# A change to a kernel

A Trainium2 kernel in raw Bass for eight cores. Each change is traced through the code before it is run; then its result is given, and at the end why.

## The inputs

From the reference program:

~~~python
D_MODEL = 1024
BATCH = 16
SEQ = 256
DEPTH = 1
DEC_BATCH = 4
DEC_SEQ = 1024
PAST_LEN = 256
GRID_W = 64
HEAD_DIM = 64
N_Q_HEADS = 8
N_KV_HEADS = 2
GQA_GROUP = N_Q_HEADS // N_KV_HEADS
Q_W = N_Q_HEADS * HEAD_DIM
KV_W = N_KV_HEADS * HEAD_DIM
LRU_W = 512
LRU_BLOCKS = 8
LRU_BW = LRU_W // LRU_BLOCKS
LRU_C = 8.0
CONV_W = 4
MIX_W = Q_W + LRU_W
IN_W = Q_W + 2 * KV_W + 2 * LRU_W
D_FF = 4 * D_MODEL
WINDOW = 128
BLK = 128
ROT_HALF = HEAD_DIM // 2
N_FREQ = ROT_HALF // 2
ROPE_THETA = 10000.0
NORM_EPS = 1e-6
NEG_INF = -1e30
def setup_inputs(seed: int = 0) -> dict:
    key = jax.random.key(seed)
    ks = jax.random.split(key, 32)
    n = jax.random.normal
    f32 = jnp.float32
    u = jax.random.uniform(ks[20], (DEPTH, 2, LRU_W), f32, minval=0.9, maxval=0.999)
    s = u ** (1.0 / LRU_C)
    lam = jnp.log(s) - jnp.log1p(-s)
    return {
        "x_prompt": n(ks[0], (BATCH, SEQ, D_MODEL), f32),
        "x_sample": n(ks[1], (DEC_BATCH, DEC_SEQ, D_MODEL), f32),
        "c": n(ks[2], (DEC_BATCH, D_MODEL), f32),
        "cache_k": n(ks[3], (DEC_BATCH, DEPTH, PAST_LEN, N_KV_HEADS, HEAD_DIM), f32),
        "cache_v": n(ks[4], (DEC_BATCH, DEPTH, PAST_LEN, N_KV_HEADS, HEAD_DIM), f32),
        "state_lru": n(ks[5], (DEC_BATCH, DEPTH, 2, LRU_W), f32),
        "c_ctx": n(ks[6], (D_MODEL,), f32),
        "mod_w": n(ks[7], (DEPTH, D_MODEL, 6 * D_MODEL), f32) * (0.5 * D_MODEL ** -0.5),
        "mod_b": n(ks[8], (DEPTH, 6 * D_MODEL), f32) * 0.02,
        "g_pre_mix": 1.0 + 0.05 * n(ks[9], (DEPTH, D_MODEL), f32),
        "g_post_mix": 1.0 + 0.05 * n(ks[10], (DEPTH, D_MODEL), f32),
        "g_pre_mlp": 1.0 + 0.05 * n(ks[11], (DEPTH, D_MODEL), f32),
        "g_post_mlp": 1.0 + 0.05 * n(ks[12], (DEPTH, D_MODEL), f32),
        "w_in": n(ks[13], (DEPTH, D_MODEL, IN_W), f32) * D_MODEL ** -0.5,
        "w_out": n(ks[14], (DEPTH, MIX_W, D_MODEL), f32) * MIX_W ** -0.5,
        "attn_sink": 0.5 * n(ks[15], (DEPTH, N_Q_HEADS), f32),
        "conv_w": n(ks[16], (DEPTH, CONV_W, LRU_W), f32) * CONV_W ** -0.5,
        "conv_b": 0.02 * n(ks[17], (DEPTH, LRU_W), f32),
        "lru_w_r": n(ks[18], (DEPTH, 2, LRU_BLOCKS, LRU_BW, LRU_BW), f32) * LRU_BW ** -0.5,
        "lru_b_r": 0.02 * n(ks[19], (DEPTH, 2, LRU_W), f32),
        "lru_w_i": n(ks[21], (DEPTH, 2, LRU_BLOCKS, LRU_BW, LRU_BW), f32) * LRU_BW ** -0.5,
        "lru_b_i": 0.02 * n(ks[22], (DEPTH, 2, LRU_W), f32),
        "lru_lam": lam,
        "mlp_w_up": n(ks[23], (DEPTH, D_MODEL, D_FF), f32) * D_MODEL ** -0.5,
        "mlp_w_down": n(ks[24], (DEPTH, D_FF, D_MODEL), f32) * D_FF ** -0.5,
    }
~~~

## The kernel

This version passes the check below. Parts that the changes do not touch are left out, as marked.

~~~python
import numpy as np
from contextlib import ExitStack
import concourse.bass as bass
import concourse.mybir as mybir
from concourse.bass_utils import run_bass_kernel_spmd
F32 = mybir.dt.float32
BF16 = mybir.dt.bfloat16
AF = mybir.ActivationFunctionType
ALU = mybir.AluOpType
D = 1024
NT = 1024
NTT = 8
DFF = 4096
V_CONVW = 0
V_CONVB = 16
V_BR = 20
V_BI = 28
V_LAM = 36
V_H0 = 44
V_FLAG = 52
V_CTXB = 53
V_C1 = 54
V_MB = 64
V_GP = 80
V_MB2 = 88
V_GM = 104
NVEC = 112
V_HC1 = 112
V_HBR = 120
V_HBI = 128
NVEC2 = 136
MOD_BUF = [0, 1, 2, 3, 4, 5, 6, 7, 5, 6, 7, 5]
MODW_USE = [1, 1, 1, 1, 1, 1, 1, 1, 2, 2, 2, 3]
MB_IDX = {4: 0, 5: 1, 10: 2, 11: 3}
UNITS = []
# ... lines 36 to 41 left out
NU = len(UNITS)
GROUP = [[k for k, u in enumerate(UNITS) if u[0] == m] for m in range(16)]
LAST = [GROUP[2 * i + 1][-1] for i in range(8)]
NPT = 18
PV_AT = {LAST[m // 2] + 2 + 4 * (m % 2) + c: (m, c) for m in range(16) for c in range(4)}
NORM_AT = {LAST[m // 2] + 7 + 4 * (m % 2): m for m in range(16)}
MIXT_AT = {LAST[i] + 13: i for i in range(8)}
MIXC_AT = {LAST[i] + 14: i for i in range(8)}
NSTEP = NU + 15
LRU_AT = {"lx0": -24, "lx1": -22, "edges": -20, "conv0": -19, "tap0": -17, "tap1": -15, "tap2": -13, "xcb": -12,
          "gate0": 0, "gate1": 2, "a0": 4, "a1": 5, "gate2": 5, "a2": 6, "gate3": 7, "sqrt": 9, "ux": 10, "u": 12, "scan0": 14, "scan1": 16, "sum": 17}
STEPS = [[] for _ in range(NSTEP)]
for _what, _off in LRU_AT.items():
    for _c in range(1 if _off >= 0 else 2, 4):
        STEPS[20 * (_c - 1) + 4 + _off].append((_what, _c))
MOD_AT = {2: 4, 4: 5, 20: 6, 26: 7, 34: 8, 40: 9, 48: 10, 54: 11}
PRE = [("lx", n) for n in range(4)] + [("rp", j) for j in range(5)] + [("kv", t) for t in range(8)] + [("gate", n) for n in range(8)]
for _m in range(8):
    PRE.append(("lg", _m))
    if _m < 5:
        PRE.append(("rp", 5 + _m))
GEN = []
# ... lines 64 to 69 left out
    if _t in MOD_AT:
        GEN.append(("mod", MOD_AT[_t]))
S_BANK = [0, 1, 2, 5]
BANK = {use: k % 8 for k, use in enumerate(PRE)}
BANK.update({use: 6 + k % 2 for k, use in enumerate(GEN)})
BEFORE = {b: a for a, b in zip(PRE, PRE[8:])}
BEFORE.update({b: a for a, b in zip(GEN, GEN[2:])})
UPS = [(cc, th) for th in range(2) for cc in range(12)] + [(4 * pc + cc, th) for pc in range(3, 8) for th in range(2) for cc in range(4)]
def build():
    nc = bass.Bass("TRN2", target_bir_lowering=False)
    def din(name, shape, dt=F32):
        return nc.dram_tensor(name, list(shape), dt, kind="ExternalInput").ap()
    def dout(name, shape, dt=F32):
        return nc.dram_tensor(name, list(shape), dt, kind="ExternalOutput").ap()
    x_d = din("x_p", [128, 8 * D])
# ... lines 85 to 90 left out
    wlx_d = din("w_lx_p", [128, 8 * 512])
# ... lines 92 to 105 left out
    nk_d = dout("new_k", [NT, 128])
    nv_d = dout("new_v", [NT, 128])
    nst_d = dout("new_state_t", [32, 128])
    x1s_d = nc.dram_tensor("x1_scratch", [NT, D], F32).ap()
    cv_src = cv_d.rearrange("(b p) n -> p b n", p=128)
    with ExitStack() as stack:
        def sb(name, shape, dt):
            return stack.enter_context(nc.sbuf_tensor(name, list(shape), dt))
        def sem(name):
            return stack.enter_context(nc.semaphore(name))
        def sems(name, n):
            return [sem("%s%d" % (name, i)) for i in range(n)]
        XA = sb("XA", [128, 16384], F32)
        XB = sb("XB", [128, 16384], F32)
        RC = sb("RC", [128, 8, 1024], BF16)
        RD = sb("RD", [128, 8, 1024], BF16)
        RF = sb("RF", [128, 4, 1024], F32)
        STG = sb("STG", [128, 4, 1024], F32)
        HB = sb("HB", [128, 2, 1024], BF16)
# ... lines 125 to 127 left out
        vecs = sb("vecs_s", [128, NVEC2], F32)
# ... lines 129 to 132 left out
        modc = sb("modc", [128, 24], F32)
# ... lines 134 to 136 left out
        DEN = sb("den", [128, 2, 4], F32)
        RI = sb("ri", [128, 2, 4], F32)
        FS = sb("FS", [128, 32], F32)
        PS = [stack.enter_context(nc.psum_tensor("ps%d" % i, [128, 1024], F32)) for i in range(4)]
        def bank(b):
            return PS[b // 2][:, (b % 2) * 512:(b % 2) * 512 + 512]
        def carve(region, off_b, nbytes, dt, pattern=None, **kw):
            ap = region[:, off_b // 4:(off_b + nbytes) // 4]
            if dt != F32:
                ap = ap.bitcast(dt)
            if pattern:
                ap = ap.rearrange(pattern, **kw)
            return ap
        wlx = carve(XA, 0, 8192, BF16, "p (k n) -> p k n", k=8)
        wlg = carve(XA, 8192, 8192, BF16, "p (k n) -> p k n", k=8)
        wq = carve(XA, 16384, 8192, BF16, "p (k n) -> p k n", k=8)
        wkv = carve(XA, 24576, 4096, BF16, "p (k n) -> p k n", k=8)
# ... lines 154 to 158 left out
        MBR = [MBR0[:, :], carve(XA, 63488, 2048, F32)]
        actT = XA[:, :].bitcast(BF16).rearrange("p (c n) -> p c n", c=32)
        LXB = [carve(XB, i * 4160, 4144, F32, "p (s n) -> p s n", s=4) for i in range(2)]
        XC = [carve(XB, 8320, 4096, F32), STG[:, 3, :]]
        XCB = [carve(XB, 12416, 2048, BF16), HB[:, 0, :]]
# ... lines 164 to 166 left out
        HS = [carve(XB, 26752 + i * 4096, 4096, F32) for i in range(2)]
        GLG = carve(XB, 34944, 8192, BF16, "p (c n) -> p c n", c=4)
        kT = carve(XB, 43136, 2560, BF16)
        V = carve(XB, 45696, 2600, BF16, "p (b g n) -> p b g n", b=10, g=2)
        KVS = [carve(XB, 48320 + 1024 * t, 1024, F32) for t in range(8)]
        RPC = [carve(XB, 56512 + 4096 * i, 2048, F32) for i in range(2)] + [carve(XA, 28672, 2048, F32)]
        RPS = [carve(XB, 58560 + 4096 * i, 2048, F32) for i in range(2)] + [carve(XA, 30720, 2048, F32)]
        PT = [carve(XB, 56512 + 1024 * i, 1024, BF16) for i in range(8)] + [carve(XA, 59904 + 1024 * i, 1024, BF16) for i in range(2)]
        PT += [RF[:, 1 + i // 4, :].bitcast(BF16)[:, (i % 4) * 512:(i % 4) * 512 + 512] for i in range(8)]
        wdn = XB[:, :].bitcast(BF16).rearrange("p (c n) -> p c n", c=32)
        RDH = [RD[:, 4 * i:4 * i + 4, :].rearrange("p a n -> p (a n)") for i in range(2)]
# ... lines 178 to 180 left out
        MODW = [carve(XB, i * 8192, 8192, BF16) for i in range(4)] + [RDH[0], A32, A48, carve(XB, 48320, 8192, BF16)]
        hT = RC
        h2T = RC
        mixT = RD
        XS = [STG[:, i, :] for i in range(4)] + [RF[:, i, :] for i in range(4)]
        WUP = [A48, A32, STG23, RDH[0], RDH[1], STG23, RDH[0], RDH[1]]
# ... lines 187 to 189 left out
        ET = [carve(XA, 40960 + 4096 * t, 4096, F32) for t in range(2)]
        XN = [STG[:, 0, :], STG[:, 1, :], RF[:, 1, :], RF[:, 2, :]] + [carve(XB, 34944 + 4096 * i, 4096, F32) for i in range(3)] + [RF[:, 1, :]]
        RL = [STG[:, i // 2, (i % 2) * 512:(i % 2) * 512 + 512] for i in range(4)]
        EJ = carve(XA, 57344, 2048, BF16)
        EJ2 = HB[:, 0, :]
        MIXS = [HB[:, 1, 512 * i:512 * i + 512] for i in range(2)]
        FST = HB[:, 1, :].bitcast(F32)[0:32, 0:128]
        fl = vecs[:, V_FLAG:V_FLAG + 1]
        def vcol(n):
            return vecs[:, n:n + 1]
        d_vecs, d_cvs, d_ident, d_identf, d_sinks, d_rope = (sem(n) for n in ("d_vecs", "d_cvs", "d_ident", "d_identf", "d_sinks", "d_rope"))
        d_masks, d_gatew, d_wkv, d_wq, d_wlx, d_wlg, d_wout, d_cv, d_ck = (sem(n) for n in ("d_masks", "d_gatew", "d_wkv", "d_wq", "d_wlx", "d_wlg", "d_wout", "d_cv", "d_ck"))
        d_modw, d_gb, d_mbr = sems("d_modw", 8), sem("d_gb"), sems("d_mbr", 2)
        d_xa, d_kvo, d_xe, d_x1s = sems("d_xa", 2), sem("d_kvo"), sems("d_xe", 2), sems("d_x1s", 8)
        d_wup, d_wdn, d_xg, d_y = sems("d_wup", 8), sem("d_wdn"), sems("d_xg", 2), sems("d_y", 2)
        d_nst = sem("d_nst")
        silu_ok, silub_ok, gemc_ok, modc_ok, gemv_ok, modadd, mod_ok = (sem(n) for n in ("silu_ok", "silub_ok", "gemc_ok", "modc_ok", "gemv_ok", "modadd", "mod_ok"))
        lam_ok, vec_ok, sinke_ok, vones_ok, ckt_ok, kctx_ok = (sem(n) for n in ("lam_ok", "vec_ok", "sinke_ok", "vones_ok", "ckt_ok", "kctx_ok"))
        a_sq, a_ln, a_rstd, a_xs, a_tr, a_hTa, a_hTd = (sem(n) for n in ("a_sq", "a_ln", "a_rstd", "a_xs", "a_tr", "a_hTa", "a_hTd"))
        kv_mm, kv_cp, v_cp, rp_mm, rp_rd, rp_s, rp_out, lg_mm, glg_ok = (sem(n) for n in ("kv_mm", "kv_cp", "v_cp", "rp_mm", "rp_rd", "rp_s", "rp_out", "lg_mm", "glg_ok"))
        s_ok, p_ok, pv_ok, den_ok, rec_ok, mixa_ok, mixt_ok, mixc_ok = (sem(n) for n in ("s_ok", "p_ok", "pv_ok", "den_ok", "rec_ok", "mixa_ok", "mixt_ok", "mixc_ok"))
        lx_mm, lx_cp, lx_edge, conv0, conv, xcb_ok, gate_mm, tanh_ok, aexp, a2_ok, sqrt_ok, usx_ok, u_ok, hs_ok, fs_ok, hsum, mixl_ok, lx_edge2 = (
            sem(n) for n in ("lx_mm", "lx_cp", "lx_edge", "conv0", "conv", "xcb_ok", "gate_mm", "tanh_ok", "aexp", "a2_ok", "sqrt_ok", "usx_ok", "u_ok", "hs_ok", "fs_ok", "hsum", "mixl_ok", "lx_edge2"))
# ... lines 213 to 215 left out
        f_mm, f_relu, f_act, g_mm, g_half, g_sq, g_sq0, g_ln, g_rstd, g_tmp, g_y = (sem(n) for n in ("f_mm", "f_relu", "f_act", "g_mm", "g_half", "g_sq", "g_sq0", "g_ln", "g_rstd", "g_tmp", "g_y"))
        def pe_gemc(pe, n):
            pe.wait_ge(d_modw[n], 16)
            wt = MODW[n].rearrange("p (k n) -> p k n", k=8)
            for j in range(4):
                for k in range(8):
                    ins = pe.matmul(bank(7)[:, 4 * n + j:4 * n + j + 1], lhsT=wt[:, k, j * 128:(j + 1) * 128], rhs=siluT[:, k:k + 1], start=k == 0, stop=k == 7)
            ins.then_inc(gemc_ok, 1)
        def pe_gemv(pe, n, b):
            pe.wait_ge(d_modw[MOD_BUF[n]], 16 * MODW_USE[n])
            wt = MODW[MOD_BUF[n]].rearrange("p (k n) -> p k n", k=8)
            for k in range(8):
                ins = pe.matmul(bank(b), lhsT=siluB[:, k, :], rhs=wt[:, k, :], start=k == 0, stop=k == 7)
            ins.then_inc(gemv_ok, 1)
        def pe_gemc2(pe, n, b):
            pe.wait_ge(d_modw[MOD_BUF[n]], 16 * MODW_USE[n])
            wt = MODW[MOD_BUF[n]].rearrange("p (k n) -> p k n", k=8)
            for j in range(4):
                for k in range(8):
                    ins = pe.matmul(bank(b)[:, j:j + 1], lhsT=wt[:, k, j * 128:(j + 1) * 128], rhs=siluT[:, k:k + 1], start=k == 0, stop=k == 7)
            ins.then_inc(gemv_ok, 1)
        def pe_before(pe, use):
            before = BEFORE.get(use)
            if before is None:
                return
            kind, n = before
            if kind == "lx":
                pe.wait_ge(lx_cp, n + 1)
            elif kind == "gate":
                pe.wait_ge(tanh_ok, n + 1)
            elif kind == "mod":
                pe.wait_ge(modadd, n - 3)
            elif kind == "rp":
                pe.wait_ge(rp_rd, 2 * n + 2)
            elif kind == "lg":
                pe.wait_ge(glg_ok, n + 1)
            elif kind == "kv":
                pe.wait_ge(kv_cp, n + 1)
        def pe_xT(pe, q):
            g, k = q // 8, q % 8
            if k == 0:
                pe.wait_ge(a_xs, 4 * g + 4)
            if q >= 7:
                done = q - 7
                pe.wait_ge(a_hTd if done % 2 else a_hTa, done // 2 + 1)
            for t in range(4):
                ins = pe.transpose(out=bank(q % 7)[:, t * 128:(t + 1) * 128], in_=XS[4 * g + t][:, k * 128:(k + 1) * 128], identity=identf[:])
            ins.then_inc(a_tr, 1)
        def pe_proj(pe, out, wt, col, th, done):
            for k in range(8):
                ins = pe.matmul(out, lhsT=wt[:, k, col:col + 128], rhs=hT[:, k, th * 512:(th + 1) * 512], start=k == 0, stop=k == 7)
            ins.then_inc(done, 1)
        def pe_rp(pe, j):
            th, jj = j // 5, j % 5
            b = BANK[("rp", j)]
            pe_before(pe, ("rp", j))
            if jj == 0:
                pe_proj(pe, bank(b), wkv, 0, th, rp_mm)
            else:
                pe_proj(pe, bank(b), wq, (jj - 1) * 128, th, rp_mm)
        def pe_lx(pe, c, th):
            pe_before(pe, ("lx", 2 * c + th))
            pe_proj(pe, bank(BANK[("lx", 2 * c + th)]), wlx, c * 128, th, lx_mm)
        def pe_lg(pe, m):
            pe_before(pe, ("lg", m))
            pe_proj(pe, bank(BANK[("lg", m)]), wlg, (m // 2) * 128, m % 2, lg_mm)
        def pe_gates(pe, c, r):
            gi, th = r // 2, r % 2
            if r == 0:
                pe.wait_ge(xcb_ok, c + 1)
            for dd in range(2):
                use = ("gate", 8 * c + 2 * r + dd)
                pe_before(pe, use)
                pe.matmul(bank(BANK[use]), lhsT=gatew[:, (gi * 2 + dd) * 4 + c, :], rhs=XCB[c % 2][:, th * 512:(th + 1) * 512], start=True, stop=True).then_inc(gate_mm, 1)
        def pe_S(pe, k):
            if k >= 4:
# ... lines 292 to 303 left out
        def pe_PV(pe, m, c):
            i, g = m // 2, m % 2
            if c == 0:
                pe.wait_ge(p_ok, GROUP[m][-1] + 1)
                if m >= 2:
                    pe.wait_ge(mixa_ok, m - 1)
                if m >= 3 and g == 1:
                    pe.wait_ge(mixc_ok, i)
            for k in GROUP[m]:
                vb = UNITS[k][1] // 128
                ins = pe.matmul(bank(3 + g)[:, c * 65:c * 65 + 65], lhsT=PT[k % NPT][:, c * 128:(c + 1) * 128], rhs=V[:, vb, g, :], start=k == GROUP[m][0], stop=k == GROUP[m][-1])
            ins.then_inc(pv_ok, 1)
        def pe_mixT(pe, i):
            pe.wait_ge(mixa_ok, 2 * i + 2)
            bb = bank(4).bitcast(BF16)
            for c in range(4):
                ins = pe.transpose(out=bb[:, c * 128:(c + 1) * 128], in_=MIXS[i % 2][:, c * 128:(c + 1) * 128], identity=ident[:])
            ins.then_inc(mixt_ok, 1)
        def pe_out(pe, t):
            if t >= 2:
                pe.wait_ge(e_tmp, t - 1)
            for hf in range(2):
                for c in range(8):
                    ins = pe.matmul(PS[t % 2][:, hf * 512:(hf + 1) * 512], lhsT=mixT[:, c, t * 128:(t + 1) * 128], rhs=wout[:, c, hf * 512:(hf + 1) * 512], start=c == 0, stop=c == 7)
            ins.then_inc(e_mm, 1)
        def pe_xnT(pe, q):
            g, k = q // 8, q % 8
            if k == 0:
                pe.wait_ge(e_xn, 4 * g + 4)
            if q >= 4:
                done = q - 4
                pe.wait_ge(e_hD if done % 2 else e_hA, done // 2 + 1)
            for t in range(4):
                ins = pe.transpose(out=bank(4 + q % 4)[:, t * 128:(t + 1) * 128], in_=XN[4 * g + t][:, k * 128:(k + 1) * 128], identity=identf[:])
            ins.then_inc(e_tr, 1)
        def tensor_program(pe):
            pe.wait_ge(d_ck, 16)
            pe.wait_ge(d_identf, 16)
            for j in range(2):
                pe.transpose(out=bank(7)[:, j * 128:j * 128 + 128], in_=ckst[:, j * 128:(j + 1) * 128], identity=identf[:]).then_inc(ckt_ok, 1)
            for q in range(7):
                pe_xT(pe, q)
            pe.wait_ge(silu_ok, 1)
            pe.wait_ge(kctx_ok, 2)
            for n in range(4):
                pe_gemc(pe, n)
            for q in range(7, 16):
                pe_xT(pe, q)
            pe.wait_ge(a_hTa, 8)
            pe.wait_ge(a_hTd, 8)
            pe.wait_ge(d_wlx, 16)
            for n in range(4):
                pe_lx(pe, n // 2, n % 2)
            pe.wait_ge(d_wkv, 16)
            pe.wait_ge(d_wq, 16)
            for j in range(5):
                pe_rp(pe, j)
            for t in range(NTT):
# ... lines 362 to 364 left out
                ins.then_inc(kv_mm, 1)
            pe.wait_ge(d_gatew, 16)
            for r in range(4):
                pe_gates(pe, 0, r)
            pe.wait_ge(d_wlg, 16)
            for m in range(8):
                pe_lg(pe, m)
                if m < 5:
                    pe_rp(pe, 5 + m)
            pe.wait_ge(d_ident, 16)
            pe.wait_ge(d_masks, 16)
            pe.wait_ge(glg_ok, 8)
            pe.wait_ge(rp_out, 10)
            pe.wait_ge(silub_ok, 8)
            pe.wait_ge(v_cp, 8)
            pe.wait_ge(kv_cp, 8)
            pe.wait_ge(d_cv, 32)
            pe.wait_ge(vones_ok, 1)
            pe_S(pe, 0)
# ... lines 384 to 459 left out
        def act_exp(act, k):
            m, col, slot, ctx = UNITS[k]
            act.wait_ge(s_ok, k + 1)
            if k >= NPT:
                act.wait_ge(pv_ok, 4 * (UNITS[k - NPT][0] + 1))
            act.activation(out=PT[k % NPT], in_=bank(S_BANK[k % 4]), func=AF.Exp, scale=0.125, bias=vcol(V_CTXB) if ctx else 0.0).then_inc(p_ok, 1)
        def act_mixc(act, i):
            act.wait_ge(mixt_ok, i + 1)
            act.activation(out=mixT[:, 0:4, i * 128:(i + 1) * 128], in_=bank(4).bitcast(BF16)[:, 0:512].rearrange("p (c n) -> p c n", c=4), func=AF.Copy).then_inc(mixc_ok, 1)
        def act_lxcp(act, c, th):
            act.wait_ge(lx_mm, 2 * c + th + 1)
            if c >= 2:
                act.wait_ge(conv, 3 * (c - 1))
            act.activation(out=LXB[c % 2][:, 2 * th:2 * th + 2, 2:258], in_=bank(BANK[("lx", 2 * c + th)]).rearrange("p (s n) -> p s n", s=2), func=AF.Copy).then_inc(lx_cp, 1)
        def act_xcb(act, c):
            act.wait_ge(conv, 3 * c + 3)
            act.activation(out=XCB[c % 2], in_=XC[c % 2], func=AF.Copy).then_inc(xcb_ok, 1)
# ... lines 477 to 499 left out
        def act_sq(act, t):
            c = 16 + 2 * t
            act.wait_ge(e_mm, t + 1)
            act.activation(out=EJ, in_=PS[t % 2][:, :], func=AF.Square, accum_out=stat[:, c:c + 1]).then_inc(e_sq, 1)
            act.wait_ge(e_sq, t + 1)
            act.activation(out=stat[:, c + 1:c + 2], in_=stat[:, c:c + 1], func=AF.Ln, scale=1.0 / D, bias=1e-6).then_inc(e_ln, 1)
            act.wait_ge(e_ln, t + 1)
            act.activation(out=stat[:, c + 1:c + 2], in_=stat[:, c + 1:c + 2], func=AF.Exp, scale=-0.5).then_inc(e_rstd, 1)
        def act_h2(act, q):
            g, k = q // 8, q % 8
            act.wait_ge(e_tr, q + 1)
            act.wait_ge(mod_ok, 6)
            act.activation(out=h2T[:, k, g * 512:(g + 1) * 512], in_=bank(4 + q % 4), func=AF.Identity, scale=modc2[:, 8 + k:9 + k], bias=modc2[:, k:k + 1]).then_inc(e_hA, 1)
        def scalar_program(act):
# ... lines 514 to 518 left out
            act.wait_ge(d_vecs, 16)
            act.activation(out=vecs[:, V_C1:V_C1 + 8], in_=vecs[:, V_LAM:V_LAM + 8], func=AF.Exp, scale=-1.0).then_inc(lam_ok, 1)
            act.wait_ge(lam_ok, 1)
            act.activation(out=vecs[:, V_C1:V_C1 + 8], in_=vecs[:, V_C1:V_C1 + 8], func=AF.Ln, bias=1.0).then_inc(lam_ok, 1)
            act.wait_ge(ckt_ok, 2)
            for j in range(2):
                act.activation(out=kT[:, 1024 + j * 128:1152 + j * 128], in_=bank(7)[:, j * 128:j * 128 + 128], func=AF.Copy).then_inc(kctx_ok, 1)
            for t in range(NTT):
                act.wait_ge(d_xa[t // 4], 16)
                if t >= 1:
                    act.wait_ge(a_sq, t)
                act.activation(out=HB[:, 1, :], in_=XS[t], func=AF.Square, accum_out=stat[:, 2 * t:2 * t + 1]).then_inc(a_sq, 1)
                act.wait_ge(a_sq, t + 1)
                act.activation(out=stat[:, 2 * t + 1:2 * t + 2], in_=stat[:, 2 * t:2 * t + 1], func=AF.Ln, scale=1.0 / D, bias=1e-6).then_inc(a_ln, 1)
                act.wait_ge(a_ln, t + 1)
                act.activation(out=stat[:, 2 * t + 1:2 * t + 2], in_=stat[:, 2 * t + 1:2 * t + 2], func=AF.Exp, scale=-0.5).then_inc(a_rstd, 1)
            act.wait_ge(modc_ok, 3)
            for q in range(0, 16, 2):
                g, k = q // 8, q % 8
                act.wait_ge(a_tr, q + 1)
                act.activation(out=hT[:, k, g * 512:(g + 1) * 512], in_=bank(q % 7), func=AF.Identity, scale=modc[:, 8 + k:9 + k], bias=modc[:, k:k + 1]).then_inc(a_hTa, 1)
            act.wait_ge(gemc_ok, 4)
            act.wait_ge(vec_ok, 2)
            for n in range(4):
# ... lines 543 to 545 left out
            for t in range(NTT):
                act.wait_ge(kv_mm, t + 1)
                act.activation(out=V[:, t, :, 0:64], in_=bank(BANK[("kv", t)])[:, 128:256].rearrange("p (g n) -> p g n", g=2), func=AF.Copy).then_inc(v_cp, 1)
                act.activation(out=KVS[t], in_=bank(BANK[("kv", t)])[:, 0:256], func=AF.Copy).then_inc(kv_cp, 1)
            for r in range(4):
                act_lru(act, 0, r)
# ... lines 552 to 554 left out
            for m in range(8):
                act.wait_ge(lg_mm, m + 1)
                act.activation(out=GLG[:, m // 2, (m % 2) * 512:(m % 2) * 512 + 512], in_=bank(BANK[("lg", m)]), func=AF.Gelu).then_inc(glg_ok, 1)
            act.wait_ge(d_sinks, 16)
            act.activation(out=sinks[:], in_=sinks[:], func=AF.Exp).then_inc(sinke_ok, 1)
# ... lines 560 to 641 left out
        def dve_norm(dve, m):
            i, g = m // 2, m % 2
            o = bank(3 + g)[:, 0:260].rearrange("p (j n) -> p j n", j=4)
            dve.wait_ge(pv_ok, 4 * m + 4)
            dve.tensor_tensor(out=DEN[:, g, :].unsqueeze(2), in0=o[:, :, 64:65], in1=sinks[:, 4 * g:4 * g + 4].unsqueeze(2), op=ALU.add).then_inc(den_ok, 1)
            dve.wait_ge(den_ok, m + 1)
            dve.reciprocal(out=RI[:, g, :], in_=DEN[:, g, :]).then_inc(rec_ok, 1)
            dve.wait_ge(rec_ok, m + 1)
            if i >= 2:
                dve.wait_ge(mixt_ok, i - 1)
            dve.tensor_tensor(out=MIXS[i % 2].rearrange("p (j n) -> p j n", j=4)[:, :, g * 64:(g + 1) * 64], in0=o[:, :, 0:64],
                              in1=RI[:, g, :].unsqueeze(2).broadcast_to([128, 4, 64]), op=ALU.mult).then_inc(mixa_ok, 1)
        def dve_rope(dve, j):
            th = j // 5
            b = BANK[("rp", j)]
            dve.wait_ge(rp_mm, j + 1)
            if j >= 3:
                dve.wait_ge(rp_out, j - 2)
            m = j % 3
            dve.stream_shuffle(out=RPS[m], in_=bank(b), mask=[(lane + 16) % 32 for lane in range(32)]).then_inc(rp_rd, 1)
            dve.tensor_tensor(out=RPC[m], in0=bank(b), in1=ropeC[:, th * 512:(th + 1) * 512], op=ALU.mult).then_inc(rp_rd, 1)
        def dve_edges(dve, c):
            lxb = LXB[c % 2]
            dve.wait_ge(lx_cp, 2 * c + 2)
            dve.memset(lxb[:, 0:1, 0:2], 0.0)
            dve.memset(lxb[:, 3:4, 258:259], 0.0)
            dve.tensor_scalar(out=lxb[:, 1:4, 0:2], in0=lxb[:, 0:3, 256:258], scalar1=fl, scalar2=None, op0=ALU.mult)
            dve.tensor_scalar(out=lxb[:, 0:3, 258:259], in0=lxb[:, 1:4, 2:3], scalar1=fl, scalar2=None, op0=ALU.mult).then_inc(lx_edge, 1)
        def dve_conv(dve, c, n):
            j = (0, 1, 3)[n]
            xc3 = XC[c % 2].rearrange("p (s n) -> p s n", s=4)
            if n == 0:
                dve.wait_ge(conv0, c + 1)
                dve.wait_ge(lx_edge, c + 1)
            else:
                dve.wait_ge(conv, 3 * c + n)
            dve.scalar_tensor_tensor(out=xc3, in0=LXB[c % 2][:, :, j:j + 256], scalar=vcol(V_CONVW + j * 4 + c), in1=xc3, op0=ALU.mult, op1=ALU.add).then_inc(conv, 1)
# ... lines 679 to 711 left out
        def dve_x1(dve, t):
            xt, tmp = X1[t], ET[t % 2]
            dve.wait_ge(e_rstd, t + 1)
            if t >= 2:
                dve.wait_ge(e_x1, t - 1)
            dve.scalar_tensor_tensor(out=tmp, in0=PS[t % 2][:, :], scalar=stat[:, 17 + 2 * t:18 + 2 * t], in1=gg1, op0=ALU.mult, op1=ALU.mult).then_inc(e_tmp, 1)
            dve.wait_ge(d_xe[t // 4], 16)
            dve.wait_ge(e_tmp, t + 1)
            dve.tensor_tensor(out=xt, in0=xt, in1=tmp, op=ALU.add).then_inc(e_x1, 1)
        def dve_xn(dve, t):
            dve.wait_ge(e_rstd2, t + 1)
            if t == 7:
                dve.wait_ge(e_tr, 8)
            dve.tensor_scalar(out=XN[t], in0=X1[t], scalar1=stat[:, 33 + 2 * t:34 + 2 * t], scalar2=None, op0=ALU.mult).then_inc(e_xn, 1)
        def dve_h2(dve, q):
            g, k = q // 8, q % 8
            dve.wait_ge(e_tr, q + 1)
            dve.tensor_scalar(out=h2T[:, k, g * 512:(g + 1) * 512], in0=bank(4 + q % 4), scalar1=modc2[:, 8 + k:9 + k], scalar2=modc2[:, k:k + 1], op0=ALU.mult, op1=ALU.add).then_inc(e_hD, 1)
        def vector_program(dve):
            dve.memset(V[:, :, :, 64:65].rearrange("p b g n -> p (b g) n"), 1.0).then_inc(vones_ok, 1)
            for t in range(NTT):
                dve.wait_ge(a_rstd, t + 1)
                dve.tensor_scalar(out=XS[t], in0=XS[t], scalar1=stat[:, 2 * t + 1:2 * t + 2], scalar2=None, op0=ALU.mult).then_inc(a_xs, 1)
            dve.wait_ge(lam_ok, 2)
            dve.tensor_scalar(out=vecs[:, V_HC1:V_HC1 + 8], in0=vecs[:, V_C1:V_C1 + 8], scalar1=-4.0, scalar2=None, op0=ALU.mult).then_inc(vec_ok, 1)
            dve.tensor_scalar(out=vecs[:, V_HBR:V_HBR + 16], in0=vecs[:, V_BR:V_BR + 16], scalar1=0.5, scalar2=None, op0=ALU.mult).then_inc(vec_ok, 1)
            dve.wait_ge(gemc_ok, 4)
            dve.tensor_tensor(out=modc[:, 0:8], in0=bank(7)[:, 0:8], in1=vecs[:, V_MB:V_MB + 8], op=ALU.add).then_inc(modc_ok, 1)
            dve.tensor_tensor(out=modc[:, 16:24], in0=bank(7)[:, 8:16], in1=vecs[:, V_MB + 8:V_MB + 16], op=ALU.add).then_inc(modc_ok, 1)
            dve.wait_ge(modc_ok, 2)
            dve.scalar_tensor_tensor(out=modc[:, 8:16], in0=modc[:, 16:24], scalar=1.0, in1=vecs[:, V_GP:V_GP + 8], op0=ALU.add, op1=ALU.mult).then_inc(modc_ok, 1)
            dve.wait_ge(modc_ok, 3)
            for q in range(1, 16, 2):
                g, k = q // 8, q % 8
                dve.wait_ge(a_tr, q + 1)
                dve.tensor_scalar(out=hT[:, k, g * 512:(g + 1) * 512], in0=bank(q % 7), scalar1=modc[:, 8 + k:9 + k], scalar2=modc[:, k:k + 1], op0=ALU.mult, op1=ALU.add).then_inc(a_hTd, 1)
            dve.wait_ge(d_rope, 32)
            dve_edges(dve, 0)
            dve_rope(dve, 0)
            for n in range(3):
                dve_conv(dve, 0, n)
# ... lines 753 to 802 left out
            for t in range(NTT - 1):
# ... lines 804 to 808 left out
                dve.wait_ge(g_tmp, t + 1)
                dve.tensor_tensor(out=xt, in0=xt, in1=tmp, op=ALU.add).then_inc(g_y, 1)
            t = NTT - 1
            xt, tmp = STG[:, t % 2, :], STG[:, 2 + t % 2, :]
            for hf in range(2):
# ... lines 814 to 816 left out
                else:
                    dve.wait_ge(g_mm, t + 1)
                    dve.wait_ge(g_sq, t + 1)
                dve.tensor_tensor(out=tmp[:, cols], in0=PS[t % 4][:, cols], in1=gg2[:, cols], op=ALU.mult).then_inc(g_tmp, 1)
            dve.wait_ge(d_xg[t % 2], 16 * (t // 2 + 1))
            dve.wait_ge(g_rstd, t + 1)
            dve.wait_ge(g_tmp, t + 2)
            for hf in range(2):
                cols = slice(hf * 512, hf * 512 + 512)
                dve.scalar_tensor_tensor(out=xt[:, cols], in0=tmp[:, cols], scalar=stat[:, 49 + 2 * t:50 + 2 * t], in1=xt[:, cols], op0=ALU.mult, op1=ALU.add).then_inc(g_y, 1)
        def pool_modw(pool, n):
            pool.dma_start(out=MODW[MOD_BUF[n]], in_=modw_d[n]).then_inc(d_modw[MOD_BUF[n]], 16)
        def pool_wup(pool, pc):
            pool.dma_start(out=WUP[pc], in_=wup_d[pc]).then_inc(d_wup[pc], 16)
        def pool_wdn(pool, q):
            pool.dma_start(out=wdn[:, q * 4:(q + 1) * 4, :].rearrange("p c n -> p (c n)"), in_=wdn_d[:, q * 4096:(q + 1) * 4096]).then_inc(d_wdn, 16)
        def pool_rope(pool, j):
            th, jj = j // 5, j % 5
            pool.wait_ge(rp_rd, 2 * j + 2)
            m = j % 3
            pool.tensor_tensor(out=RPS[m], in0=RPS[m], in1=ropeS[:, th * 512:(th + 1) * 512], op=ALU.mult).then_inc(rp_s, 1)
            pool.wait_ge(rp_s, j + 1)
            dst = kT[:, th * 512:(th + 1) * 512] if jj == 0 else qT[:, jj - 1, th * 512:(th + 1) * 512]
            pool.tensor_tensor(out=dst, in0=RPC[m], in1=RPS[m], op=ALU.add).then_inc(rp_out, 1)
        def pool_xcb(pool, c):
            pool.wait_ge(conv, 3 * c + 3)
            pool.wait_ge(gate_mm, 8 * (c - 1))
            pool.wait_ge(xcb_ok, c)
            pool.tensor_copy(out=XCB[c % 2], in_=XC[c % 2]).then_inc(xcb_ok, 1)
        def pool_conv0(pool, c):
            pool.wait_ge(lx_cp, 2 * c + 2)
            if c >= 2:
                pool.wait_ge(usx_ok, 2 * (c - 1))
                pool.wait_ge(xcb_ok, c - 1)
            pool.tensor_scalar(out=XC[c % 2].rearrange("p (s n) -> p s n", s=4), in0=LXB[c % 2][:, :, 2:258], scalar1=vcol(V_CONVW + 8 + c), scalar2=vcol(V_CONVB + c),
                               op0=ALU.mult, op1=ALU.add).then_inc(conv0, 1)
        def pool_sum(pool, c):
            pool.wait_ge(fs_ok, 2 * c + 2)
            pool.tensor_tensor(out=HS[0], in0=HS[0], in1=HS[1], op=ALU.add).then_inc(hsum, 1)
            pool.wait_ge(hsum, c + 1)
            pool.wait_ge(glg_ok, 8)
            pool.tensor_tensor(out=mixT[:, 4 + c, :], in0=HS[0], in1=GLG[:, c, :], op=ALU.mult).then_inc(mixl_ok, 1)
        def gpsimd_program(pool):
            pool.wait_ge(d_xa[1], 16)
            for n in range(4):
                pool_modw(pool, n)
            pool.dma_start(out=wlx.rearrange("p k n -> p (k n)"), in_=wlx_d).then_inc(d_wlx, 16)
            pool.dma_start(out=wkv.rearrange("p k n -> p (k n)"), in_=wkv_d).then_inc(d_wkv, 16)
            pool.dma_start(out=wq.rearrange("p k n -> p (k n)"), in_=wq_d).then_inc(d_wq, 16)
            pool.dma_start(out=gatew[:], in_=gatew_d.rearrange("p (m n) -> p m n", m=16)).then_inc(d_gatew, 16)
            pool.dma_start(out=wlg.rearrange("p k n -> p (k n)"), in_=wlg_d).then_inc(d_wlg, 16)
            pool.dma_start(out=masks, in_=mask_d.rearrange("p (m n) -> p m n", m=4)).then_inc(d_masks, 16)
            pool.dma_start(out=ident[:], in_=ident_d).then_inc(d_ident, 16)
            pool.wait_ge(vones_ok, 1)
            for g in range(2):
                pool.dma_start(out=V[:, 8:10, g, 0:64], in_=cv_src[:, :, g * 64:(g + 1) * 64]).then_inc(d_cv, 16)
            pool_modw(pool, 4)
            pool_modw(pool, 5)
            pool.wait_ge(d_vecs, 16)
            pool.wait_ge(d_rope, 32)
            pool_conv0(pool, 0)
            pool_conv0(pool, 1)
            for j in range(10):
                pool_rope(pool, j)
            pool_sum(pool, 0)
            for t in range(NSTEP):
# ... lines 883 to 889 left out
                if t == 0:
                    pool.wait_ge(rp_out, 10)
                    pool_modw(pool, 6)
                    pool.wait_ge(d_kvo, 64)
                    pool_modw(pool, 7)
                if t == 5:
# ... lines 896 to 938 left out
        def sp_mbr(sp, n):
            u = MB_IDX[n]
            if u >= 2:
                sp.wait_ge(mod_ok, u - 1)
            sp.dma_start(out=MBR[u % 2], in_=modb_d[0:1, n * 512:(n + 1) * 512].broadcast_to([128, 512])).then_inc(d_mbr[u % 2], 16)
        def sync_program(sp):
            sp.dma_start(out=cvs[:], in_=cvec_d).then_inc(d_cvs, 16)
            sp.dma_start(out=vecs[:, 0:NVEC], in_=vecs_d).then_inc(d_vecs, 16)
            sp.dma_start(out=identf[:], in_=ident_d).then_inc(d_identf, 16)
            sp.dma_start(out=ckst[:, 0:256].rearrange("p (b n) -> p b n", b=2), in_=ck_d.rearrange("(b p) n -> p b n", p=128)).then_inc(d_ck, 16)
            sp.dma_start(out=STG[:, :, :].rearrange("p t n -> p (t n)"), in_=x_d[:, 0:4096]).then_inc(d_xa[0], 16)
            sp.dma_start(out=RF[:, :, :].rearrange("p t n -> p (t n)"), in_=x_d[:, 4096:8192]).then_inc(d_xa[1], 16)
            sp.dma_start(out=sinks[:], in_=sink_d).then_inc(d_sinks, 16)
            sp.dma_start(out=ropeC, in_=ropec_d).then_inc(d_rope, 16)
            sp.dma_start(out=ropeS, in_=ropes_d).then_inc(d_rope, 16)
            sp_mbr(sp, 4)
            sp_mbr(sp, 5)
            sp.wait_ge(a_tr, 16)
            sp.dma_start(out=gg1, in_=gvec_d[1:2, :].broadcast_to([128, D])).then_inc(d_gb, 16)
            sp.dma_start(out=gg2, in_=gvec_d[3:4, :].broadcast_to([128, D])).then_inc(d_gb, 16)
            for h in range(2):
                sp.wait_ge(kv_cp, 4 * h + 4)
                src = carve(XB, 48320 + 4096 * h, 4096, F32, "p (t n) -> p t n", t=4)
                sp.dma_start(out=nk_d[h * 512:(h + 1) * 512, :].rearrange("(t p) n -> p t n", p=128), in_=src[:, :, 0:128]).then_inc(d_kvo, 16)
                sp.dma_start(out=nv_d[h * 512:(h + 1) * 512, :].rearrange("(t p) n -> p t n", p=128), in_=src[:, :, 128:256]).then_inc(d_kvo, 16)
            sp.wait_ge(lx_mm, 8)
            sp.wait_ge(lg_mm, 8)
            sp.wait_ge(rp_out, 10)
            sp.dma_start(out=XA[:, 0:4096], in_=x_d[:, 0:4096]).then_inc(d_xe[0], 16)
            for n in (10, 11):
                sp_mbr(sp, n)
            sp.wait_ge(mixa_ok, 16)
            sp.wait_ge(mixl_ok, 4)
            sp.wait_ge(gemv_ok, 8)
            sp.dma_start(out=XB[:, 12288:16384], in_=x_d[:, 4096:8192]).then_inc(d_xe[1], 16)
            sp.wait_ge(fst_cp, 1)
            sp.dma_start(out=nst_d, in_=FST).then_inc(d_nst, 16)
            for t in range(NTT):
                sp.wait_ge(e_x1, t + 1)
                sp.dma_start(out=x1s_d[t * 128:(t + 1) * 128, :], in_=X1[t]).then_inc(d_x1s[t], 16)
            sp.wait_ge(f_act, 64)
            for t in range(NTT + 1):
                if t < NTT:
                    sp.wait_ge(d_x1s[t], 16)
                    if t >= 2:
                        sp.wait_ge(d_y[t % 2], 16 * (t // 2))
                    sp.dma_start(out=STG[:, t % 2, :], in_=x1s_d[t * 128:(t + 1) * 128, :]).then_inc(d_xg[t % 2], 16)
                if t >= 1:
                    u = t - 1
                    for hf in range(2 if u == NTT - 1 else 1):
                        cols = slice(hf * 512, hf * 512 + 512) if u == NTT - 1 else slice(0, D)
                        sp.wait_ge(g_y, u + 1 + hf)
                        sp.dma_start(out=y_d[u * 128:(u + 1) * 128, cols], in_=STG[:, u % 2, cols]).then_inc(d_y[u % 2], 16)
            sp.wait_ge(d_kvo, 64)
            sp.wait_ge(d_nst, 16)
            for bufn in range(2):
                sp.wait_ge(d_y[bufn], 64 + 16 * bufn)
        with nc.Block() as block:
            @block.tensor
            def _(e):
                tensor_program(e)
            @block.scalar
            def _(e):
                scalar_program(e)
            @block.vector
            def _(e):
                vector_program(e)
            @block.gpsimd
            def _(e):
                gpsimd_program(e)
            @block.sync
            def _(e):
                sync_program(e)
    return nc
N_Q_HEADS = 8
HEAD_DIM = 64
def _host_layout(inputs):
# ... lines 1016 to 1024 left out
    def parts(w, cols):
        return np.ascontiguousarray(w[:, cols].reshape(-1, 128, len(cols)).transpose(1, 0, 2).reshape(128, -1))
    lx_w = parts(w_in, lx_cols)
    lg_w = parts(w_in, lg_cols)
    kv_w = parts(w_in, kv_cols)
    q_w = parts(w_in, q_cols)
    mod_w = np.asarray(inputs["mod_w"][0], f32)
# ... lines 1032 to 1038 left out
    def pl(v):
        return np.asarray(v, f32).reshape(4, 128).T
# ... lines 1041 to 1128 left out
_CACHE = {}
# ... lines 1130 to 1143 left out
~~~

## The check

Each version is built for the chip and then run in the instruction-level simulator with its race detector on. The run must end, and the outputs must be finite and agree with the reference within bounds. A version can fail by a data race, a semaphore race, a deadlock, NaN or inf, wrong values, a read of memory that it has not written, or a refusal by the build. The simulator fills memory that was never written with NaN and refuses most reads of bytes that still belong to an earlier tile. The race detector takes semaphore waits and drains, with what follows from them, as order. Queue order serves between TensorE's matmuls and transposes, except in the row-tile case below; on another engine it does not order a compute instruction's write after an earlier compute instruction's read, whatever the distance. It also counts as data races, when nothing orders them, two engines on one PSUM bank and 32-partition quadrant, reads included; two matmuls from different row tiles of one tiling mode into one bank and quadrant; and two Pool instructions in which different Q7 cores both read or both write the same 16 partitions, the cores being counted from each operand's start partition. A wait on an engine's compute instruction covers its earlier compute instructions. Most reads of SBUF or PSUM bytes last written under another tensor's name are refused, padding included.

## Change 1, to the kernel above

~~~diff
--- before.py
+++ after.py
@@ -55,6 +55,7 @@
     for _c in range(1 if _off >= 0 else 2, 4):
         STEPS[20 * (_c - 1) + 4 + _off].append((_what, _c))
 MOD_AT = {2: 4, 4: 5, 20: 6, 26: 7, 34: 8, 40: 9, 48: 10, 54: 11}
+XT_AT = [(g, k0 + k) for k0 in (0, 4) for g in range(2) for k in range(4)]
 PRE = [("lx", n) for n in range(4)] + [("rp", j) for j in range(5)] + [("kv", t) for t in range(8)] + [("gate", n) for n in range(8)]
 for _m in range(8):
     PRE.append(("lg", _m))
@@ -70,7 +71,7 @@
     if _t in MOD_AT:
         GEN.append(("mod", MOD_AT[_t]))
 S_BANK = [0, 1, 2, 5]
-BANK = {use: k % 8 for k, use in enumerate(PRE)}
+BANK = {use: (k + 2) % 8 for k, use in enumerate(PRE)}
 BANK.update({use: 6 + k % 2 for k, use in enumerate(GEN)})
 BEFORE = {b: a for a, b in zip(PRE, PRE[8:])}
 BEFORE.update({b: a for a, b in zip(GEN, GEN[2:])})
@@ -147,7 +148,7 @@
             if pattern:
                 ap = ap.rearrange(pattern, **kw)
             return ap
-        wlx = carve(XA, 0, 8192, BF16, "p (k n) -> p k n", k=8)
+        wlx = carve(XA, 0, 8192, BF16, "p (h k n) -> p h k n", h=2, k=8)
         wlg = carve(XA, 8192, 8192, BF16, "p (k n) -> p k n", k=8)
         wq = carve(XA, 16384, 8192, BF16, "p (k n) -> p k n", k=8)
         wkv = carve(XA, 24576, 4096, BF16, "p (k n) -> p k n", k=8)
@@ -252,7 +253,7 @@
             elif kind == "kv":
                 pe.wait_ge(kv_cp, n + 1)
         def pe_xT(pe, q):
-            g, k = q // 8, q % 8
+            g, k = XT_AT[q]
             if k == 0:
                 pe.wait_ge(a_xs, 4 * g + 4)
             if q >= 7:
@@ -275,7 +276,7 @@
                 pe_proj(pe, bank(b), wq, (jj - 1) * 128, th, rp_mm)
         def pe_lx(pe, c, th):
             pe_before(pe, ("lx", 2 * c + th))
-            pe_proj(pe, bank(BANK[("lx", 2 * c + th)]), wlx, c * 128, th, lx_mm)
+            pe_proj(pe, bank(BANK[("lx", 2 * c + th)]), wlx[:, c // 2], (c % 2) * 128, th, lx_mm)
         def pe_lg(pe, m):
             pe_before(pe, ("lg", m))
             pe_proj(pe, bank(BANK[("lg", m)]), wlg, (m // 2) * 128, m % 2, lg_mm)
@@ -345,14 +346,20 @@
                 pe_xT(pe, q)
             pe.wait_ge(silu_ok, 1)
             pe.wait_ge(kctx_ok, 2)
-            for n in range(4):
+            for n in (0, 2):
                 pe_gemc(pe, n)
-            for q in range(7, 16):
+            for q in range(7, 15):
                 pe_xT(pe, q)
+            for n in (1, 3):
+                pe_gemc(pe, n)
+            pe_xT(pe, 15)
+            pe.wait_ge(a_hTa, 6)
+            pe.wait_ge(a_hTd, 6)
+            pe.wait_ge(d_wlx, 16)
+            pe_lx(pe, 0, 0)
             pe.wait_ge(a_hTa, 8)
             pe.wait_ge(a_hTd, 8)
-            pe.wait_ge(d_wlx, 16)
-            for n in range(4):
+            for n in range(1, 4):
                 pe_lx(pe, n // 2, n % 2)
             pe.wait_ge(d_wkv, 16)
             pe.wait_ge(d_wq, 16)
@@ -371,6 +378,7 @@
                 pe_lg(pe, m)
                 if m < 5:
                     pe_rp(pe, 5 + m)
+            pe.wait_ge(d_wlx, 32)
             pe.wait_ge(d_ident, 16)
             pe.wait_ge(d_masks, 16)
             pe.wait_ge(glg_ok, 8)
@@ -532,9 +540,9 @@
                 act.activation(out=stat[:, 2 * t + 1:2 * t + 2], in_=stat[:, 2 * t:2 * t + 1], func=AF.Ln, scale=1.0 / D, bias=1e-6).then_inc(a_ln, 1)
                 act.wait_ge(a_ln, t + 1)
                 act.activation(out=stat[:, 2 * t + 1:2 * t + 2], in_=stat[:, 2 * t + 1:2 * t + 2], func=AF.Exp, scale=-0.5).then_inc(a_rstd, 1)
-            act.wait_ge(modc_ok, 3)
             for q in range(0, 16, 2):
-                g, k = q // 8, q % 8
+                g, k = XT_AT[q]
+                act.wait_ge(modc_ok, 3 if k < 4 else 6)
                 act.wait_ge(a_tr, q + 1)
                 act.activation(out=hT[:, k, g * 512:(g + 1) * 512], in_=bank(q % 7), func=AF.Identity, scale=modc[:, 8 + k:9 + k], bias=modc[:, k:k + 1]).then_inc(a_hTa, 1)
             act.wait_ge(gemc_ok, 4)
@@ -735,18 +743,20 @@
             dve.wait_ge(lam_ok, 2)
             dve.tensor_scalar(out=vecs[:, V_HC1:V_HC1 + 8], in0=vecs[:, V_C1:V_C1 + 8], scalar1=-4.0, scalar2=None, op0=ALU.mult).then_inc(vec_ok, 1)
             dve.tensor_scalar(out=vecs[:, V_HBR:V_HBR + 16], in0=vecs[:, V_BR:V_BR + 16], scalar1=0.5, scalar2=None, op0=ALU.mult).then_inc(vec_ok, 1)
-            dve.wait_ge(gemc_ok, 4)
-            dve.tensor_tensor(out=modc[:, 0:8], in0=bank(7)[:, 0:8], in1=vecs[:, V_MB:V_MB + 8], op=ALU.add).then_inc(modc_ok, 1)
-            dve.tensor_tensor(out=modc[:, 16:24], in0=bank(7)[:, 8:16], in1=vecs[:, V_MB + 8:V_MB + 16], op=ALU.add).then_inc(modc_ok, 1)
-            dve.wait_ge(modc_ok, 2)
-            dve.scalar_tensor_tensor(out=modc[:, 8:16], in0=modc[:, 16:24], scalar=1.0, in1=vecs[:, V_GP:V_GP + 8], op0=ALU.add, op1=ALU.mult).then_inc(modc_ok, 1)
-            dve.wait_ge(modc_ok, 3)
-            for q in range(1, 16, 2):
-                g, k = q // 8, q % 8
-                dve.wait_ge(a_tr, q + 1)
-                dve.tensor_scalar(out=hT[:, k, g * 512:(g + 1) * 512], in0=bank(q % 7), scalar1=modc[:, 8 + k:9 + k], scalar2=modc[:, k:k + 1], op0=ALU.mult, op1=ALU.add).then_inc(a_hTd, 1)
+            for h in range(2):
+                f = 4 * h
+                dve.wait_ge(gemc_ok, 2 * h + 2)
+                dve.tensor_tensor(out=modc[:, f:f + 4], in0=bank(7)[:, f:f + 4], in1=vecs[:, V_MB + f:V_MB + f + 4], op=ALU.add).then_inc(modc_ok, 1)
+                dve.tensor_tensor(out=modc[:, 16 + f:20 + f], in0=bank(7)[:, 8 + f:12 + f], in1=vecs[:, V_MB + 8 + f:V_MB + 12 + f], op=ALU.add).then_inc(modc_ok, 1)
+                dve.wait_ge(modc_ok, 3 * h + 2)
+                dve.scalar_tensor_tensor(out=modc[:, 8 + f:12 + f], in0=modc[:, 16 + f:20 + f], scalar=1.0, in1=vecs[:, V_GP + f:V_GP + f + 4], op0=ALU.add, op1=ALU.mult).then_inc(modc_ok, 1)
+                dve.wait_ge(modc_ok, 3 * h + 3)
+                for q in range(8 * h + 1, 8 * h + 8, 2):
+                    g, k = XT_AT[q]
+                    dve.wait_ge(a_tr, q + 1)
+                    dve.tensor_scalar(out=hT[:, k, g * 512:(g + 1) * 512], in0=bank(q % 7), scalar1=modc[:, 8 + k:9 + k], scalar2=modc[:, k:k + 1], op0=ALU.mult, op1=ALU.add).then_inc(a_hTd, 1)
+            dve_edges(dve, 0)
             dve.wait_ge(d_rope, 32)
-            dve_edges(dve, 0)
             dve_rope(dve, 0)
             for n in range(3):
                 dve_conv(dve, 0, n)
@@ -826,6 +836,8 @@
                 dve.scalar_tensor_tensor(out=xt[:, cols], in0=tmp[:, cols], scalar=stat[:, 49 + 2 * t:50 + 2 * t], in1=xt[:, cols], op0=ALU.mult, op1=ALU.add).then_inc(g_y, 1)
         def pool_modw(pool, n):
             pool.dma_start(out=MODW[MOD_BUF[n]], in_=modw_d[n]).then_inc(d_modw[MOD_BUF[n]], 16)
+        def pool_wlx(pool, h):
+            pool.dma_start(out=wlx[:, h].rearrange("p k n -> p (k n)"), in_=wlx_d[:, h * 2048:(h + 1) * 2048]).then_inc(d_wlx, 16)
         def pool_wup(pool, pc):
             pool.dma_start(out=WUP[pc], in_=wup_d[pc]).then_inc(d_wup[pc], 16)
         def pool_wdn(pool, q):
@@ -858,13 +870,14 @@
             pool.tensor_tensor(out=mixT[:, 4 + c, :], in0=HS[0], in1=GLG[:, c, :], op=ALU.mult).then_inc(mixl_ok, 1)
         def gpsimd_program(pool):
             pool.wait_ge(d_xa[1], 16)
-            for n in range(4):
+            for n in (0, 2, 1, 3):
                 pool_modw(pool, n)
-            pool.dma_start(out=wlx.rearrange("p k n -> p (k n)"), in_=wlx_d).then_inc(d_wlx, 16)
+            pool_wlx(pool, 0)
             pool.dma_start(out=wkv.rearrange("p k n -> p (k n)"), in_=wkv_d).then_inc(d_wkv, 16)
             pool.dma_start(out=wq.rearrange("p k n -> p (k n)"), in_=wq_d).then_inc(d_wq, 16)
             pool.dma_start(out=gatew[:], in_=gatew_d.rearrange("p (m n) -> p m n", m=16)).then_inc(d_gatew, 16)
             pool.dma_start(out=wlg.rearrange("p k n -> p (k n)"), in_=wlg_d).then_inc(d_wlg, 16)
+            pool_wlx(pool, 1)
             pool.dma_start(out=masks, in_=mask_d.rearrange("p (m n) -> p m n", m=4)).then_inc(d_masks, 16)
             pool.dma_start(out=ident[:], in_=ident_d).then_inc(d_ident, 16)
             pool.wait_ge(vones_ok, 1)
@@ -873,9 +886,9 @@
             pool_modw(pool, 4)
             pool_modw(pool, 5)
             pool.wait_ge(d_vecs, 16)
-            pool.wait_ge(d_rope, 32)
             pool_conv0(pool, 0)
             pool_conv0(pool, 1)
+            pool.wait_ge(d_rope, 32)
             for j in range(10):
                 pool_rope(pool, j)
             pool_sum(pool, 0)
@@ -943,24 +956,25 @@
             sp.dma_start(out=MBR[u % 2], in_=modb_d[0:1, n * 512:(n + 1) * 512].broadcast_to([128, 512])).then_inc(d_mbr[u % 2], 16)
         def sync_program(sp):
             sp.dma_start(out=cvs[:], in_=cvec_d).then_inc(d_cvs, 16)
+            sp.dma_start(out=STG[:, :, :].rearrange("p t n -> p (t n)"), in_=x_d[:, 0:4096]).then_inc(d_xa[0], 16)
             sp.dma_start(out=vecs[:, 0:NVEC], in_=vecs_d).then_inc(d_vecs, 16)
             sp.dma_start(out=identf[:], in_=ident_d).then_inc(d_identf, 16)
             sp.dma_start(out=ckst[:, 0:256].rearrange("p (b n) -> p b n", b=2), in_=ck_d.rearrange("(b p) n -> p b n", p=128)).then_inc(d_ck, 16)
-            sp.dma_start(out=STG[:, :, :].rearrange("p t n -> p (t n)"), in_=x_d[:, 0:4096]).then_inc(d_xa[0], 16)
             sp.dma_start(out=RF[:, :, :].rearrange("p t n -> p (t n)"), in_=x_d[:, 4096:8192]).then_inc(d_xa[1], 16)
             sp.dma_start(out=sinks[:], in_=sink_d).then_inc(d_sinks, 16)
+            sp.wait_ge(d_wlx, 16)
             sp.dma_start(out=ropeC, in_=ropec_d).then_inc(d_rope, 16)
             sp.dma_start(out=ropeS, in_=ropes_d).then_inc(d_rope, 16)
+            for h in range(2):
+                sp.wait_ge(kv_cp, 4 * h + 4)
+                src = carve(XB, 48320 + 4096 * h, 4096, F32, "p (t n) -> p t n", t=4)
+                sp.dma_start(out=nk_d[h * 512:(h + 1) * 512, :].rearrange("(t p) n -> p t n", p=128), in_=src[:, :, 0:128]).then_inc(d_kvo, 16)
+                sp.dma_start(out=nv_d[h * 512:(h + 1) * 512, :].rearrange("(t p) n -> p t n", p=128), in_=src[:, :, 128:256]).then_inc(d_kvo, 16)
             sp_mbr(sp, 4)
             sp_mbr(sp, 5)
             sp.wait_ge(a_tr, 16)
             sp.dma_start(out=gg1, in_=gvec_d[1:2, :].broadcast_to([128, D])).then_inc(d_gb, 16)
             sp.dma_start(out=gg2, in_=gvec_d[3:4, :].broadcast_to([128, D])).then_inc(d_gb, 16)
-            for h in range(2):
-                sp.wait_ge(kv_cp, 4 * h + 4)
-                src = carve(XB, 48320 + 4096 * h, 4096, F32, "p (t n) -> p t n", t=4)
-                sp.dma_start(out=nk_d[h * 512:(h + 1) * 512, :].rearrange("(t p) n -> p t n", p=128), in_=src[:, :, 0:128]).then_inc(d_kvo, 16)
-                sp.dma_start(out=nv_d[h * 512:(h + 1) * 512, :].rearrange("(t p) n -> p t n", p=128), in_=src[:, :, 128:256]).then_inc(d_kvo, 16)
             sp.wait_ge(lx_mm, 8)
             sp.wait_ge(lg_mm, 8)
             sp.wait_ge(rp_out, 10)
@@ -1025,6 +1039,7 @@
     def parts(w, cols):
         return np.ascontiguousarray(w[:, cols].reshape(-1, 128, len(cols)).transpose(1, 0, 2).reshape(128, -1))
     lx_w = parts(w_in, lx_cols)
+    lx_w = np.ascontiguousarray(lx_w.reshape(128, 8, 2, 256).transpose(0, 2, 1, 3).reshape(128, 4096))
     lg_w = parts(w_in, lg_cols)
     kv_w = parts(w_in, kv_cols)
     q_w = parts(w_in, q_cols)
~~~

### Trace

1. The diff, in order.
- `XT_AT`: new (g, k) order for 16 transposes. q 0–3 are g0 k0–3, 4–7 g1 k0–3, 8–11 g0 k4–7, 12–15 g1 k4–7.
- `BANK`: PRE banks become (k+2)%8, so lx uses 2–5 and rp0–4 use 6, 7, 0, 1, 2.
- `wlx`: XA bytes 0–8191 now viewed as two halves h of 4096 bytes.
- `pe_xT`, `pe_lx`: new indices; channel block c reads half c//2.
- `tensor_program`: gemc 0, 2, then xT 7–14, then gemc 1, 3, then xT 15; lx(0,0) after counts of 6; a later wait `d_wlx` 32.
- `scalar_program`: `modc_ok` 3 or 6 per q.
- `vector_program`: modc in two halves; edges before the rope wait.
- Pool: modw order 0, 2, 1, 3; `pool_wlx(0)` and `pool_wlx(1)`, both on `d_wlx`; conv0 before the rope wait.
- SP: first x load earlier; rope behind `d_wlx` 16; kv output before mbr and gg.
- Host: lx_w permuted.

2. Does `XT_AT` feed the right source? At q=0, k=0 waits `a_xs` 4; at q=4 (1,0) it waits 8; q=8 (0,4) has no wait but 8 is already held on the queue. Consumers use the same table: ACT takes even q, DVE odd q, each writing `hT[:, k, g*512...]`. Last trip q=15 is (1,7). Consistent on all three engines.

3. Can the interleaving of gemc and xT deadlock? xT 0–6 need no drain. gemc 0 and 2 bring `gemc_ok` to 2; DVE h=0 then raises `modc_ok` to 3. ACT drains q 0, 2, 4, 6 (k<4) and DVE drains 1, 3, 5, 7. xT 14 waits done=7, which is `a_hTd` 4, reached at q=7 in h=0. So gemc 1 and 3 are reached, `gemc_ok` becomes 4, `modc_ok` 6. xT 15 waits done=8, `a_hTa` 5, ACT's q=8 needing `modc_ok` 6, which is now available. No cycle.

4. Bank 7: could gemc 1, 3 write while DVE h=0 reads? PE passed `a_hTd` 4 for xT 14 before gemc 1. That increment sits on a DVE instruction after both bank 7 reads of h=0, and a wait covers earlier instructions of that engine. The h=1 reads wait `gemc_ok` 4. gemc n writes columns 4n to 4n+3: n=0 gives 0–3, n=2 gives 8–11, exactly what h=0 reads; n=1, 3 give 4–7 and 12–15 for f=4. `start=True` clears written bits over the bank but not data (the Trainium skill's PSUM page), and each earlier group has ended. Closed.

5. modc columns: h=1 writes 4–7, 12–15 and 20–23, while ACT may read 0–3 and 8–11. Disjoint. `modc_ok` 5 is 3 plus the two adds of h=1. The printed waits order each chain.

6. Is lx(0,0) early? It waits 6 and 6: ACT has drained q≤10 and DVE q≤11, so g0 has k 0–7 in hT. It writes bank 2, whose last transpose was q=9 (9%7), DVE's fifth drain. Drains of q 12–15 are in banks 5, 6, 0, 1. No conflict. lx 1–3 write banks 3, 4, 5 after counts of 8. rp1 writes bank 7 after `a_hTd` 8, past DVE's modc reads.

7. The rotated PRE banks: `BEFORE` pairs use k with k+8, still one bank apart by 8, so its waits hold: kv waits lx_cp and rp_rd, gates wait rp_rd or kv_cp. Attention starts after `glg_ok` 8, `rp_out` 10, `kv_cp` 8; the eight gate uses at k 17–24 are followed by uses 25–32, each waiting `tanh_ok`. Closed, as far as printed.

8. wlx layout: host reshapes [128, 8, 2, 256] to [128, 2, 8, 256], so columns h*2048 to h*2048+2047 hold k-major 256-wide rows. `wlx[:, c // 2]` with column (c%2)*128 picks channel block c: c=1 gives half 0 column 128, c=3 half 1 column 128. Values agree. c=0, 1 run in the prelude; `STEPS` places lx0 for c=2 at 20+4−24=0, after the `d_wlx` 32 wait. The cast DMA is on GpSimd, as the Trainium skill's DMA page requires.

9. SP: does rope behind `d_wlx` 16 stall? Pool issues wlx 0 after `d_xa[1]`, which SP issued earlier without a wait. kv output waits `kv_cp`, needing rope for rp and conv0 for `lx_cp`; conv0 needs only lx and `d_vecs`. mbr 4, 5 come later than kv but serve mod uses after attention starts. No printed cycle. Conv0 before the rope wait touches XC and LXB only after `lx_cp` 2 or 4; it depends on nothing rope supplies.

10. Now the semaphore `d_wlx`. `pool_wlx(0)` does `.then_inc(d_wlx, 16)`; Pool then issues wkv, wq, gatew and wlg with no wait, and `pool_wlx(1)` increments the same `d_wlx` by 16. PE has `pe.wait_ge(d_wlx, 16)` before lx(0,0), and SP has `sp.wait_ge(d_wlx, 16)` before ropeC. Does anything hold the second DMA until the first has met those waits? Between the two calls Pool has no wait at all, and the one before them is `d_xa[1]`. So both transfers can be in flight.

11. Does queue order rescue it? The Trainium skill's DMA page says that the 16 engines finish independently, each adding 1, and that with two DMAs in flight on one semaphore a wait for the first one's total can be met by the second one's early completions. Nothing orders DMAs across the engines. So 16 may be reached as, say, 12 from half 0 and 4 from half 1, and lx(0,0) would read half 0 bytes not landed. Other shared semaphores whose waits are printed differ: `d_rope` is waited at 32, `d_cv` at 32, `d_kvo` at 64, each the full total. `d_modw` has one per buffer. `d_xg` reuses one only after an earlier wait through the chain. `d_wlx` 16 out of 32 is thus a partial wait on two unordered increments.

12. Later reads of wlx: `d_wlx` 32 covers both halves, and SP's overwrite of XA waits `lx_mm` 8. Those hold.

13. Left out are act_lru, dve_lru, pe_S, parts of the programs and most of `_host_layout`; none can add a wait between the two printed pool_wlx calls. Ranking: the partial `d_wlx` wait is certain by structure on every schedule. The unlanded read of wlx is its consequence and depends on timing. The forecast is a semaphore race on `d_wlx`.

Verdict before the run: it fails with a semaphore race (chance of passing: 10 in 100).

### Result

The version failed with a semaphore race.

~~~text
SemaphoreRace: SP (I-4361) waits for semaphore $110 d_wlx >= 16, which can be met by Pool (I-4212) (incremented it to 16) and also by Pool (I-4217) (incremented it to 32): on hardware the wait may pass after either.
~~~

## Trying a fix

Step 10 found this fault: SP's `d_wlx >= 16` before `ropeC` can be met by either `pool_wlx` DMA (I-4212, I-4217). PE's printed wait for 16 shares it. Each half needs its own semaphore, which keeps the early start; no other printed wait has the slip.

~~~diff
--- before.py
+++ after.py
@@ -204,5 +204,5 @@
         d_xa, d_kvo, d_xe, d_x1s = sems("d_xa", 2), sem("d_kvo"), sems("d_xe", 2), sems("d_x1s", 8)
         d_wup, d_wdn, d_xg, d_y = sems("d_wup", 8), sem("d_wdn"), sems("d_xg", 2), sems("d_y", 2)
-        d_nst = sem("d_nst")
+        d_nst, d_wlx2 = sem("d_nst"), sem("d_wlx2")
         silu_ok, silub_ok, gemc_ok, modc_ok, gemv_ok, modadd, mod_ok = (sem(n) for n in ("silu_ok", "silub_ok", "gemc_ok", "modc_ok", "gemv_ok", "modadd", "mod_ok"))
         lam_ok, vec_ok, sinke_ok, vones_ok, ckt_ok, kctx_ok = (sem(n) for n in ("lam_ok", "vec_ok", "sinke_ok", "vones_ok", "ckt_ok", "kctx_ok"))
@@ -379,5 +379,5 @@
                 if m < 5:
                     pe_rp(pe, 5 + m)
-            pe.wait_ge(d_wlx, 32)
+            pe.wait_ge(d_wlx2, 16)
             pe.wait_ge(d_ident, 16)
             pe.wait_ge(d_masks, 16)
@@ -838,5 +838,5 @@
             pool.dma_start(out=MODW[MOD_BUF[n]], in_=modw_d[n]).then_inc(d_modw[MOD_BUF[n]], 16)
         def pool_wlx(pool, h):
-            pool.dma_start(out=wlx[:, h].rearrange("p k n -> p (k n)"), in_=wlx_d[:, h * 2048:(h + 1) * 2048]).then_inc(d_wlx, 16)
+            pool.dma_start(out=wlx[:, h].rearrange("p k n -> p (k n)"), in_=wlx_d[:, h * 2048:(h + 1) * 2048]).then_inc(d_wlx2 if h else d_wlx, 16)
         def pool_wup(pool, pc):
             pool.dma_start(out=WUP[pc], in_=wup_d[pc]).then_inc(d_wup[pc], 16)
~~~

`d_wlx` now gains 16 from half 0 alone, so the waits of PE and SP mean that half has landed. `d_wlx2` gains 16 from half 1, and PE waits for it before the units of c=2 and c=3. One more semaphore is taken; the message numbers `d_wlx` 110, and the limit is the 256 on the core, of which some are reserved. The main risk is a second fault, hidden so far, in left-out lines about the moved DMAs. Printed orderings of banks and buffers hold. Chance of passing: 88 in 100.

The patched version passed the check.

The pass confirms that `d_wlx` with one load and `d_wlx2` with the other end the reported race; the patched version was not run on a chip. The patch cures the fault and gives up nothing of the change, the early `pe_lx(pe, 0, 0)` included. Another place was a Pool wait for `d_wlx` 16 ahead of `pool_wlx(pool, 1)`, which would hold Pool's later DMAs.

## Why change 1 failed

The deciding rule comes from the message and from the DMA page of the Trainium skill: a count says how many increments have arrived, not which DMA made them, so two loads in flight on one semaphore can together fill the first one's share.

In the kernel before the change one DMA loaded all of `wlx`, so 16 was its total.

A chip is exposed too: by that page PE could read half 0 before it has all landed (not run). SP's early pass would only advance the rope loads.

The trace in hindsight. Steps 10 and 11 decided it. Two details are wrong.
Step 7: "gates wait rp_rd or kv_cp": all eight gates (17 to 24) follow indices 9 to 16, which are kv 0 to 7, so the wait is always on `kv_cp`.
Step 9: "conv0 for `lx_cp`": the wait runs the other way, since `pool_conv0` waits for `lx_cp` and `act_lxcp` waits on `conv` only from c = 2. `kv_cp` does need conv0, through queue order: Pool issues `pool_conv0` ahead of `pool_rope`, whose `rp_out` `dve_rope` awaits from j = 3, and on the Vector queue `dve_conv`, which awaits `conv0`, comes after `dve_rope(dve, 0)` and likely before later rope calls, which are left out.
Step 7 also leans partly on left-out lines: PE's kv loop is not printed in full.

To carry over. When one DMA is split into two that raise the same semaphore, check whether something orders the second one's increment after the wait for the first one's share, or after the first one's increment; without either order that wait can be met by either, so each load needs its own semaphore or a wait for the full total.
